# A change to a kernel

A Trainium2 kernel in raw Bass for eight cores. Each change is traced through the code before it is run; then its result is given, and at the end why.

## The inputs

From the reference program:

~~~python
D_MODEL = 1024
BATCH = 8
SEQ = 2048
DEPTH = 1
PLE_DIM = 256
D_FF = 2816
CONV_CH = 512
CONV_K = 3
SSM_WIDTH = 512
SSM_GROUP = 16
SSM_GROUPS = SSM_WIDTH // SSM_GROUP
SSM_STATE = 64
ALPHA = (2.0 * DEPTH) ** 0.25
BETA = (8.0 * DEPTH) ** -0.25
LN_EPS = 1e-5
IN_COLS = 3 * CONV_CH + SSM_WIDTH + 2 * D_MODEL
def setup_inputs(seed: int = 0) -> dict:
    key = jax.random.key(seed)
    ks = jax.random.split(key, 40)
    f32 = jnp.float32
    nrm = lambda k, shape, s: (jax.random.normal(k, shape, f32) * s)
    L = DEPTH
    def gain(k):
        return 1.0 + nrm(k, (L, D_MODEL), 0.01)
    def bias(k, n=D_MODEL):
        return nrm(k, (L, n), 0.01)
    n_idx = jnp.arange(SSM_STATE, dtype=f32)
    lam_re = -0.5 + nrm(ks[20], (L, SSM_GROUPS, SSM_STATE), 0.01)
    lam_im = math.pi * n_idx[None, None, :] + nrm(ks[21], (L, SSM_GROUPS, SSM_STATE), 0.01)
    log_step = jax.random.uniform(ks[22], (L, SSM_GROUPS), f32,
                                  math.log(0.001), math.log(0.1))
    return {
        "x": jax.random.normal(ks[0], (BATCH, SEQ, D_MODEL), f32),
        "p": jax.random.normal(ks[1], (DEPTH, BATCH, SEQ, PLE_DIM), f32),
        "ffn1_w_in": nrm(ks[2], (L, D_MODEL, 2 * D_FF), D_MODEL ** -0.5),
        "ffn1_w_out": nrm(ks[3], (L, D_FF, D_MODEL), BETA * D_FF ** -0.5),
        "ln1_g": gain(ks[4]),
        "ln1_b": bias(ks[5]),
        "mix_w_in": nrm(ks[6], (L, D_MODEL, IN_COLS), D_MODEL ** -0.5),
        "conv_w": nrm(ks[7], (L, CONV_K, CONV_CH), CONV_K ** -0.5),
        "conv_b": bias(ks[8], CONV_CH),
        "conv_w_out": nrm(ks[9], (L, CONV_CH, D_MODEL), BETA * CONV_CH ** -0.5),
        "ssm_lam_re": lam_re,
        "ssm_lam_im": lam_im,
        "ssm_log_step": log_step,
        "ssm_b_re": nrm(ks[23], (L, SSM_GROUPS, SSM_STATE, SSM_GROUP), (2.0 * SSM_GROUP) ** -0.5),
        "ssm_b_im": nrm(ks[24], (L, SSM_GROUPS, SSM_STATE, SSM_GROUP), (2.0 * SSM_GROUP) ** -0.5),
        "ssm_c_re": nrm(ks[25], (L, SSM_GROUPS, SSM_GROUP, SSM_STATE), (2.0 * SSM_STATE) ** -0.5),
        "ssm_c_im": nrm(ks[26], (L, SSM_GROUPS, SSM_GROUP, SSM_STATE), (2.0 * SSM_STATE) ** -0.5),
        "ssm_d": nrm(ks[27], (L, SSM_GROUPS, SSM_GROUP), 1.0),
        "ssm_w_glu": nrm(ks[28], (L, SSM_WIDTH, 2 * D_MODEL), BETA * SSM_WIDTH ** -0.5),
        "mix_w_out": nrm(ks[29], (L, D_MODEL, D_MODEL), BETA * D_MODEL ** -0.5),
        "ln2_g": gain(ks[10]),
        "ln2_b": bias(ks[11]),
        "ffn2_w_in": nrm(ks[12], (L, D_MODEL, 2 * D_FF), D_MODEL ** -0.5),
        "ffn2_w_out": nrm(ks[13], (L, D_FF, D_MODEL), BETA * D_FF ** -0.5),
        "ln3_g": gain(ks[14]),
        "ln3_b": bias(ks[15]),
        "ple_w_in": nrm(ks[16], (L, PLE_DIM, D_MODEL), BETA * PLE_DIM ** -0.5),
        "ple_w_gate": nrm(ks[17], (L, D_MODEL, D_MODEL), D_MODEL ** -0.5),
        "ln4_g": gain(ks[18]),
        "ln4_b": bias(ks[19]),
    }
~~~

## The kernel

This version passes the check below. Parts that the changes do not touch are left out, as marked.

~~~python
import math
from contextlib import ExitStack
import numpy as np
import concourse.bass as bass
import concourse.mybir as mybir
from concourse.bass_utils import run_bass_kernel_spmd
F32 = mybir.dt.float32
BF16 = mybir.dt.bfloat16
U8 = mybir.dt.uint8
AF = mybir.ActivationFunctionType
ALU = mybir.AluOpType
D = 1024
SEQ = 2048
DFF = 2816
NF = DFF // 128
NJ = NF // 2
PLE = 256
ALPHA = 2.0 ** 0.25
EPS = 1e-5
NCORES = 8
PT_AFTER = (31, 32, 33, 34)
TP_AFTER = (35, 37, 39, 41)
NM = 6
MIX_UNITS = [(ft, th) for ft in range(8) for th in range(2)]
WCH = [(0, 6), (6, 12), (12, 17), (17, 22)]
KB = 1024
def chunk_of(k):
    return [i for i, (a, b) in enumerate(WCH) if a <= k < b][0]
def mixer_order():
    def cc(ct):
        return [("cc", ct, th) for th in range(2)]
    def cb(ct):
        return [("cb", ct, th) for th in range(2)]
    gc = [("gc", ft, th) for ft in range(NM) for th in range(2)]
    out = [("su", s) for s in range(8)] + cc(0) + [("ut", q) for q in range(4)]
    out += [("cc", 1, 0), ("e", 0), ("cc", 1, 1), ("e", 1), ("cb", 0, 0), ("e", 2), ("cb", 0, 1), ("e", 3)]
    out += cc(2) + cb(1) + cc(3) + cb(2) + cb(3) + gc[:5]
    out += [("y", 0), gc[5], ("y", 1), gc[6], ("y", 2), gc[7], ("y", 3), gc[8], ("st", 0), gc[9], ("st", 1), gc[10]]
    out += [("st", 2), ("st", 3), gc[11]]
    for ft, th in MIX_UNITS:
        if ft >= NM:
            out.append(("gc", ft, th))
        out += [("gs", ft, th), ("ga", ft, th)]
    return out
def psum_order():
    out = []
    for m in range(2):
        for st in range(2):
            for j in range(NJ):
                for f in (2 * j, 2 * j + 1):
                    for th in range(2):
                        out.append(("f", m, st, f, th))
                        if m == 0 and st == 0 and 2 * f + th in PT_AFTER:
                            out.append(("pt", PT_AFTER.index(2 * f + th)))
                        if m == 0 and st == 0 and 2 * f + th in TP_AFTER:
                            out.append(("tp", TP_AFTER.index(2 * f + th)))
            for s in range(9):
                if s < 8:
                    out.append(("o", m, st, s))
                if s > 0:
                    out.append(("t", m, 1 + 2 * st, s - 1))
            if st == 0:
                out += [(k[0], m) + k[1:] for k in mixer_order()]
                for s in range(10):
                    if s < 8:
                        out.append(("mo", m, s))
                    if s > 1:
                        out.append(("t", m, 2, s - 2))
        out += [(k, m, s) for s in range(8) for k in ("pg", "pe")]
    return out
PSN = {k: i for i, k in enumerate(psum_order())}
def weight_order():
    out = []
    for m in range(2):
        for st in range(2):
            out += [("f", m, st, j) for j in range(NJ)]
            if st == 0:
                out += [("su", m), ("cc", m, 0), ("cb", m), ("cc", m, 1)] + [("gc", m, q) for q in range(3)]
                out += [("gs", m, q) for q in range(3)] + [("gc", m, 3), ("gs", m, 3)]
        out += [("pg", m, hf) for hf in range(2)]
    return out
WKEYS = weight_order()
WN = {k: i for i, k in enumerate(WKEYS)}
def last_use_of_weights(key):
    if key[0] == "f":
        return ("f", key[1], key[2], 2 * key[3] + 1, 1)
    if key[0] == "cc":
        return ("cc", key[1], 2 * key[2] + 1, 1)
    if key[0] == "su":
        return ("su", key[1], 7)
    if key[0] == "cb":
        return ("cb", key[1], 3, 1)
    if key[0] == "gc":
        return ("gc", key[1], 2 * key[2] + 1, 1)
    if key[0] == "gs":
        return ("ga", key[1], 2 * key[2] + 1, 1)
    return ("pg", key[1], 7)
def tile_no(m, ln, s):
    return (m * 4 + ln) * 8 + s
def build_program():
    nc = bass.Bass("TRN2", target_bir_lowering=False)
    es = ExitStack()
    def din(name, shape):
        return nc.dram_tensor(name, list(shape), F32, kind="ExternalInput").ap()
# ... lines 105 to 123 left out
    cs_d = nc.dram_tensor("phasors", [128, 2, 16, 128], F32).ap()
    out_d = nc.dram_tensor("out", [SEQ, D], F32, kind="ExternalOutput").ap()
    OFF = {}
    cur = 0
    for name, nbytes in (("X", 32 * KB), ("XT", 16 * KB), ("GB", 8 * KB), ("R1", 44 * KB), ("R2", 44 * KB),
                         ("R3", 24 * KB), ("S5C", 24 * KB), ("MISC", 16000)):
        OFF[name] = cur
        cur += nbytes
    arena = es.enter_context(nc.sbuf_tensor("arena", [128, cur], U8))
    def view(off, dtype, shape):
        n = 1
        for s in shape:
            n *= s
        a = arena[:, off:off + n * (4 if dtype == F32 else 2)].bitcast(dtype)
        if len(shape) == 1:
            return a
        names = " ".join("d%d" % i for i in range(len(shape)))
        kw = {"d%d" % i: shape[i] for i in range(len(shape) - 1)}
        return a.rearrange("p (%s) -> p %s" % (names, names), **kw)
    mo = OFF["MISC"]
    def misc(shape, dtype=F32):
        nonlocal mo
        n = 1
        for s in shape:
            n *= s
        v = view(mo, dtype, shape)
        mo = (mo + n * (4 if dtype == F32 else 2) + 63) // 64 * 64
        return v
    R1o, R2o = OFF["R1"], OFF["R2"]
    X = view(OFF["X"], F32, [8, 1024])
    XT = view(OFF["XT"], BF16, [8, 1024])
    GB = view(OFF["GB"], F32, [2, 1024])
    H = view(R1o, BF16, [NF, 1024])
    WOUT = view(R2o, BF16, [NF, 1024])
    WS = [view(OFF["R3"] + 8 * KB * i, BF16, [4096]) for i in range(3)]
    WS8 = [w.rearrange("p (k c) -> p k c", k=8) for w in WS]
    TOEP = view(OFF["S5C"], BF16, [32, 128])
    PT = view(OFF["S5C"] + 8 * KB, BF16, [32, 2, 64])
    QB = view(OFF["S5C"] + 16 * KB, BF16, [16, 2, 128])
    CSP = view(OFF["S5C"], F32, [2, 16, 129])
    IDF = misc([128])
    IDB = misc([128], BF16)
    XBo = mo
    MASK4 = misc([512])
    PWR = misc([2, 16, 8])
    mo = max(mo, XBo + 4 * KB)
    XB = [view(XBo + 2 * KB * i, BF16, [1024]) for i in range(2)]
    CW = misc([4, 4])
    VH = misc([4, 8])
    SC = misc([16, 2])
    RHO = misc([16])
    P128 = misc([2, 16])
    CT = misc([2, 16, 2])
    DSK = misc([32])
    LNS = [misc([6]) for _ in range(2)]
    HALFPI = misc([1])
    VV1o = mo
    SM = misc([22, 16])
    PW = misc([2, 16, 9])
    mo = VV1o + 4160
    TO = mo
    TMPA = [misc([512]) for _ in range(2)]
    EPS4 = misc([1])
    EPS1 = misc([1])
    EPS16 = misc([1])
    MHALF = misc([1])
    assert mo <= OFF["MISC"] + 16000
    GBs = view(OFF["GB"], F32, [6, 16, 16])
    PN = view(OFF["X"], F32, [16, 2, 128])
    QN = view(OFF["X"] + 16 * KB, F32, [16, 2, 128])
    PNB = view(OFF["X"] + 16 * KB, BF16, [16, 2, 128])
    TMASK = view(OFF["X"] + 24 * KB, F32, [2, 4, 128])
    TA = view(R2o, F32, [16, 128])
    (LR, LI, LS, DT, AA, TH, MAG, ZR, ZI, T1, T2, T3, T4,
     AR, DEN, WR, WI, ER, NI, IR, II) = [SM[:, i, :] for i in range(21)]
    CS = view(R1o, F32, [2, 16, 128])
    SU4 = view(R1o + 16 * KB, BF16, [32, 8, 16])
    UT = view(R1o + 24 * KB, BF16, [32, 128])
    V = view(R1o + 32 * KB, F32, [16, 2, 128])
    TR = [view(R1o + 48 * KB + 4 * KB * i, F32, [4, 2, 128]) for i in range(2)]
    SBF = view(R1o + 56 * KB, BF16, [16, 2, 128])
    CBZ = view(R1o + 64 * KB, BF16, [4, 1024])
    VV = [view(R1o + 72 * KB, F32, [8, 129]), view(VV1o, F32, [8, 129])]
    ZZ = [view(R1o + 72 * KB + 4160 + 4 * KB * i, F32, [8, 128]) for i in range(2)]
    M1 = [view(R1o + o * KB, F32, [1024]) for o in (16, 20, 72, 76, 80, 84)]
    WMO = view(R1o, BF16, [8, 1024])
    MT = [view(R1o + 24 * KB + 4 * KB * i, F32, [2, 512]) for i in range(2)]
    MG = view(R1o + 32 * KB, BF16, [8, 1024])
    STM = view(R1o + 48 * KB, BF16, [8, 512])
    ST_ = view(R1o + 56 * KB, BF16, [4, 1024])
    WPI = view(R1o + 24 * KB, BF16, [2, 1024])
    PTT = view(R1o + 8 * KB, BF16, [2, 1024])
    EEp = [view(R1o + 12 * KB + 4 * KB * i, F32, [1024]) for i in range(2)]
    T_LN = [view(TO, F32, [1024])] * 3 + [view(R1o + 20 * KB, F32, [1024])]
    PSALL = es.enter_context(nc.psum_tensor("psall", [128, 4096], F32))
    def bank(key, h=0):
        b = 2 * (PSN[key] % 4) + h
        return PSALL[:, 512 * b:512 * b + 512]
    def pair(key):
        b = 2 * (PSN[key] % 4)
        return PSALL[:, 512 * b:512 * b + 1024]
    def sem(name):
        return es.enter_context(nc.semaphore(name))
    s_full = sem("psum_full")
    s_free = [sem("psum_free%d" % i) for i in range(4)]
    s_x = [sem("x_loaded%d" % i) for i in range(8)]
    s_out = [sem("out_stored%d" % i) for i in range(8)]
    s_gb = sem("gb_loaded")
    s_p = sem("p_loaded")
    s_wpi = sem("ple_w_in_loaded")
    s_xt = [sem("xt_loaded%d" % i) for i in range(2)]
# ... lines 235 to 244 left out
    s_a = sem("act_steps")
# ... lines 246 to 259 left out
    def full(eng, key):
        eng.wait_ge(s_full, PSN[key] + 1)
    def free(ins, key):
        ins.then_inc(s_free[PSN[key] % 4], 1)
    def wait_freed(eng, key):
        eng.wait_ge(s_free[PSN[key] % 4], PSN[key] // 4 + 1)
    x_v = x_d.rearrange("(m c s) d -> m c s d", m=2, s=8)
    o_v = out_d.rearrange("(m c s) d -> m c s d", m=2, s=8)
    def sp_program(sp):
        sp.dma_start(out=SM[:, 0:3, :].rearrange("p a b -> p (a b)"), in_=lam_d).then_inc(s_par, 16)
        sp.dma_start(out=GBs[:, 0:4, :, :].rearrange("p a b c -> p (a b c)"), in_=bc_d).then_inc(s_bc, 16)
        sp.dma_start(out=DSK, in_=dsk_d).then_inc(s_bc, 16)
        sp.dma_start(out=CW.rearrange("p a b -> p (a b)"), in_=cw_d).then_inc(s_bc, 16)
        sp.wait_ge(s_pw, 1)
        sp.dma_start(out=cs_d, in_=CSP[:, :, :, 0:128]).then_inc(s_cs[0], 16)
# ... lines 275 to 296 left out
    def pool_program(pool):
# ... lines 298 to 303 left out
        def slot_of(key):
            n = WN[key]
            if n >= 3:
                full(pool, last_use_of_weights(WKEYS[n - 3]))
            return n % 3
        def load(key, src):
            i = slot_of(key)
            n = 3072 if key[0] == "gc" else 4096
            pool.dma_start(out=WS[i][:, 0:n], in_=src).then_inc(s_ws[i], 16)
        def load_wout(st, ci):
            a, b = WCH[ci]
            pool.dma_start(out=WOUT[:, a:b, :], in_=wo_d[st][:, a:b, :]).then_inc(s_wo[ci], 16)
        def load_xt(m, th):
            pool.dma_start(out=XT[:, :, th * 512:(th + 1) * 512],
                           in_=xt_d[m, th].rearrange("p (k c) -> p k c", k=8)).then_inc(s_xt[th], 16)
        def rstd(m, ln, s):
            n = tile_no(m, ln, s)
            st = LNS[n % 2]
            pool.wait_ge(s_var, n + 1)
            pool.tensor_tensor(st[:, 5:6], st[:, 3:4], MHALF, ALU.pow).then_inc(s_rstd, 1)
# ... lines 324 to 328 left out
        for m in range(2):
            for st in range(2):
                for j in range(NJ):
                    if j + 3 < NJ:
                        load(("f", m, st, j + 3), wi_d[st][j + 3])
                    if j % 2 == 0 and j < 8:
                        if j == 0 and st == 0 and m == 1:
                            full(pool, ("o", 0, 1, 7))
                        if j == 0 and st == 1:
                            full(pool, ("mo", m, 7))
                        ci = j // 2 if m + st > 0 else (1, 2, 3, 0)[j // 2]
                        if m + st == 0 and ci == 0:
                            pool.wait_ge(s_ptdv, 2)
                        load_wout(st, ci)
# ... lines 343 to 379 left out
    def pe_program(pe):
        order = iter(psum_order())
        def take(key):
            assert next(order) == key, key
            n = PSN[key]
            if n >= 4:
                pe.wait_ge(s_free[n % 4], n // 4)
        def weights(key):
            i = WN[key] % 3
            pe.wait_ge(s_ws[i], 16 * (WN[key] // 3 + 1))
            return i
        def transposes(m, ln, s):
            key = ("t", m, ln, s)
            n = tile_no(m, ln - 1, s)
            pe.wait_ge(s_xb, 24 * m + 8 * (ln - 1) + s + 1)
            take(key)
            psb = bank(key).bitcast(BF16)
            for k in range(8):
                ins = pe.transpose(psb[:, k * 128:(k + 1) * 128], XB[n % 2][:, k * 128:(k + 1) * 128], IDB)
            ins.then_inc(s_full, 1)
# ... lines 400 to 436 left out
        def tables_pt(q):
            if q == 0:
                pe.wait_ge(s_ptdv, 1)
            take(("pt", q))
            for i in range(8):
                gp, ri = 4 * q + i // 2, i % 2
                ins = pe.transpose(pair(("pt", q))[:, i * 128:(i + 1) * 128], PN[:, gp, ri, :], IDF)
            ins.then_inc(s_full, 1)
        def tables_tp(q):
            if q == 0:
                pe.wait_ge(s_ptan, 5)
            take(("tp", q))
            for par in range(2):
                sl = slice(par * 64, (par + 1) * 64)
                for gpl in range(4):
                    gp = 4 * q + gpl
                    for ri in range(2):
                        ins = pe.matmul(bank(("tp", q), par)[:, gpl * 128:(gpl + 1) * 128], lhsT=PNB[sl, gp, ri, :],
                                        rhs=QB[sl, gp, ri, :], start=ri == 0, stop=ri == 1)
            ins.then_inc(s_full, 1)
        def mixer(m):
            for key in mixer_order():
# ... lines 459 to 484 left out
                elif kind == "ut":
                    q = key[1]
                    if q == 0:
                        for s in range(4, 8):
                            wait_freed(pe, ("su", m, s))
                    take(full_key)
                    psb = b0.bitcast(BF16)
# ... lines 492 to 494 left out
                elif kind == "e":
                    q = key[1]
                    wait_freed(pe, ("ut", m, q))
                    take(full_key)
                    for gpl in range(4):
# ... lines 500 to 505 left out
                elif kind == "gc":
# ... lines 507 to 511 left out
                    if ft == 0 and th == 0:
                        for i in range(4):
                            wait_freed(pe, ("cb", m, 2 + i // 2, i % 2))
                    take(full_key)
                    for k in range(8):
# ... lines 517 to 533 left out
                elif kind == "st":
                    kt = key[1]
                    wait_freed(pe, ("y", m, kt))
                    take(full_key)
                    psb = b0.bitcast(BF16)
                    for t in range(8):
                        ins = pe.transpose(psb[:, t * 128:(t + 1) * 128], STM[:, t, kt * 128:(kt + 1) * 128], IDB)
                elif kind == "gs":
                    ft, th = key[1:]
                    hs = slice(th * 512, (th + 1) * 512)
                    w = WS[weights(("gs", m, ft // 2))][:, 2048 * (ft % 2):2048 * (ft % 2) + 2048]
                    wgs = w[:, 0:1024].rearrange("p (k c) -> p k c", k=8)
                    wga = w[:, 1024:1536].rearrange("p (k c) -> p k c", k=4)
                    wgb = w[:, 1536:2048].rearrange("p (k c) -> p k c", k=4)
                    take(full_key)
                    for k in range(8):
                        pe.matmul(b0, lhsT=wgs[:, k, :], rhs=XT[:, k, hs], start=k == 0, stop=k == 7)
                    if ft == 0 and th == 0:
                        for kt in range(4):
                            wait_freed(pe, ("st", m, kt))
                    for k in range(4):
                        ins = pe.matmul(b1, lhsT=wgb[:, k, :], rhs=ST_[:, k, hs], start=k == 0, stop=k == 3)
                else:
                    take(full_key)
                    for k in range(4):
                        ins = pe.matmul(b0, lhsT=wga[:, k, :], rhs=ST_[:, k, hs], start=k == 0, stop=k == 3)
                ins.then_inc(s_full, 1)
            pe.wait_ge(s_wmo, 16 * (m + 1))
            for s in range(10):
                if s < 8:
                    key = ("mo", m, s)
                    if s % 4 == 0:
                        pe.wait_ge(s_tm, 16 * m + 15 + s // 4)
# ... lines 567 to 601 left out
    def act_program(act):
        def evac_t(m, ln, s):
            key = ("t", m, ln, s)
            full(act, key)
            free(act.activation(out=XT[:, :, s * 128:(s + 1) * 128],
                                in_=bank(key).bitcast(BF16).rearrange("p (a b) -> p a b", a=8), func=AF.Copy), key)
        def square(m, l, s, src_key):
            n = tile_no(m, l, s)
            if src_key is None:
                act.wait_ge(s_z4, 8 * m + s + 1)
            else:
                wait_freed(act, src_key)
            if s >= 2 and l < 3:
                full(act, ("t", m, l + 1, s - 2))
            act.activation(out=XB[n % 2], in_=X[:, s, :], func=AF.Square, accum_out=LNS[n % 2][:, 4:5]).then_inc(s_sq, 1)
        def cast(m, l, s):
            n = tile_no(m, l, s)
            act.wait_ge(s_y, n + 1)
            act.activation(out=XB[n % 2], in_=X[:, s, :], func=AF.Copy).then_inc(s_xb, 1)
        def tables_pt(q):
            key = ("pt", q)
            full(act, key)
            if q == 0:
                act.wait_ge(s_cs[0], 16)
            for i in range(4):
                gp = 4 * q + i
                ins = act.activation(out=PT[:, 2 * gp:2 * gp + 2, :, :],
                                     in_=pair(key)[:, i * 256:(i + 1) * 256].rearrange(
                                         "p (ri par n) -> p par ri n", ri=2, par=2), func=AF.Copy)
            free(ins, key)
        def tables_cast(i):
            if i < 2:
                act.wait_ge(s_ptdv, 2)
                act.activation(out=QB[:, 8 * i:8 * i + 8], in_=QN[:, 8 * i:8 * i + 8], func=AF.Copy).then_inc(s_ptan, 1)
            else:
                act.wait_ge(s_ptan, 4)
                for h in range(2):
                    ins = act.activation(out=PNB[:, 8 * h:8 * h + 8], in_=PN[:, 8 * h:8 * h + 8], func=AF.Copy)
                ins.then_inc(s_ptan, 1)
        def ffn(m, st):
            for f in range(NF):
                for th in range(2):
                    u = 2 * f + th
                    if m == 0 and st == 0 and u == 1:
                        act.wait_ge(s_par, 16)
                        act.activation(out=DT, in_=LS, func=AF.Exp).then_inc(s_ptan, 1)
                    if m == 0 and st == 0 and u == 2:
                        act.wait_ge(s_v, 2)
                        act.activation(out=MAG, in_=AA, func=AF.Exp)
                        act.activation(out=RHO, in_=AA, func=AF.Exp, scale=8.0)
                        act.activation(out=ER, in_=AA, func=AF.Exp, scale=-8.0)
                        act.activation(out=ZI, in_=TH, func=AF.Sin, scale=1.0 / 32)
                        act.activation(out=ZR, in_=TH, func=AF.Sin, scale=1.0 / 32, bias=HALFPI).then_inc(s_ptan, 1)
                    key = ("f", m, st, f, th)
                    full(act, key)
                    if u >= 2:
                        wait_freed(act, ("f", m, st, (u - 2) // 2, th))
                    act.activation(out=TMPA[u % 2], in_=bank(key, 0), func=AF.Silu).then_inc(s_silu, 1)
                    if m == 0 and st == 0 and u in PT_AFTER:
                        tables_pt(PT_AFTER.index(u))
                        if u - PT_AFTER[0] < 3:
                            tables_cast(u - PT_AFTER[0])
            for s in range(8):
                square(m, 2 * st, s, ("o", m, st, s))
                if s > 0:
                    evac_t(m, 1 + 2 * st, s - 1)
                cast(m, 2 * st, s)
            evac_t(m, 1 + 2 * st, 7)
        def mixer(m):
            for key in mixer_order():
                kind, full_key = key[0], (key[0], m) + key[1:]
                b0, b1 = bank(full_key, 0), bank(full_key, 1)
                if kind == "su" and key[1] % 2 == 0:
                    full(act, full_key)
                    free(act.activation(out=SU4[:, :, key[1], :], in_=b0.rearrange("p (g j) -> p g j", g=32),
                                        func=AF.Copy), full_key)
                elif kind == "cc":
                    ct, th = key[1:]
                    u = 2 * ct + th
                    full(act, full_key)
                    if u >= 2:
                        wait_freed(act, ("cc", m, ct - 1, th))
                    act.activation(out=TMPA[th], in_=b1, func=AF.Copy).then_inc(s_silu, 1)
                    if th == 1:
                        wait_freed(act, ("cc", m, ct, 0))
                        wait_freed(act, ("cc", m, ct, 1))
                        if ct >= 2:
                            wait_freed(act, ("cb", m, ct - 2, 0))
                            wait_freed(act, ("cb", m, ct - 2, 1))
                        if m == 0 and ct == 0:
                            act.wait_ge(s_bc, 48)
                        act.activation(out=ZZ[ct % 2], in_=VV[ct % 2][:, :, 1:129], func=AF.Identity,
                                       bias=CW[:, ct, 3:4], scale=CW[:, ct, 2:3]).then_inc(s_z0, 1)
                elif kind == "ut" and key[1] % 2 == 0:
                    q = key[1]
                    full(act, full_key)
                    free(act.activation(out=UT[:, 8 * q:8 * q + 8, :].rearrange("p a b -> p (a b)"),
                                        in_=b0.bitcast(BF16), func=AF.Copy), full_key)
                elif kind == "gc":
                    ft, th = key[1:]
                    full(act, full_key)
                    if ft == 0:
                        wait_freed(act, ("cc", m, 3, th))
                    elif ft <= NM:
                        wait_freed(act, ("gc", m, ft - 1, th))
                    else:
                        act.wait_ge(s_tm, 16 * m + 2 * ft + th - 1)
                    act.activation(out=TMPA[th], in_=b0, func=AF.Tanh, scale=0.5).then_inc(s_sig, 1)
                elif kind == "y":
                    q = key[1]
                    full(act, full_key)
                    if q == 0:
                        act.wait_ge(s_sbf, 4 * m + 4)
                    for par in range(2):
                        ins = act.activation(
                            out=STM[:, :, 128 * q:128 * q + 128].rearrange("p t (g two i) -> p two g t i", two=2, i=16)[:, par],
                            in_=bank(full_key, par).rearrange("p (g t i) -> p g t i", g=4, t=8),
                            func=AF.Gelu_apprx_tanh)
                    free(ins, full_key)
                elif kind == "st" and key[1] % 2 == 0:
                    full(act, full_key)
                    if key[1] == 0:
                        full(act, ("y", m, 3))
                    free(act.activation(out=ST_[:, key[1], :], in_=b0.bitcast(BF16), func=AF.Copy), full_key)
                elif kind == "gs":
                    u = 2 * key[1] + key[2]
                    full(act, full_key)
                    if u >= 2:
                        act.wait_ge(s_tm, 16 * m + u - 1)
                    free(act.activation(out=MT[u % 2], in_=pair(full_key).rearrange("p (a b) -> p a b", a=2),
                                        func=AF.Tanh, scale=0.5), full_key)
            for s in range(8):
                square(m, 1, s, ("mo", m, s))
                if s > 1:
                    evac_t(m, 2, s - 2)
# ... lines 737 to 739 left out
        def ple(m):
            for s in range(8):
                key = ("pg", m, s)
                full(act, key)
                if s >= 2:
                    act.wait_ge(s_z4, 8 * m + s - 1)
                free(act.activation(out=EEp[s % 2], in_=pair(key), func=AF.Sigmoid), key)
                square(m, 3, s, None)
        act.wait_ge(s_const, 2)
# ... lines 749 to 753 left out
    def dve_program(dve):
        nv = 0
        def chain(ins):
            nonlocal nv
            ins.then_inc(s_v, 1)
            nv += 1
            dve.wait_ge(s_v, nv)
        def tt(o, a, b, op):
            chain(dve.tensor_tensor(o, a, b, op))
        def ts(o, a, s1, s2, op0, op1=None):
            if s2 is None:
                chain(dve.tensor_scalar(o, a, s1, None, op0))
            else:
                chain(dve.tensor_scalar(o, a, s1, s2, op0, op1))
        def cp(o, a):
            chain(dve.tensor_copy(o, a))
        def ln(m, l, s, src, src_key, scal, eps):
            n = tile_no(m, l, s)
# ... lines 772 to 776 left out
            ins = dve.scalar_tensor_tensor(out=X[:, s, :], in0=X[:, s, :], scalar=scal, in1=src, op0=ALU.mult,
                                           op1=ALU.add, accum_out=st[:, 0:1])
            if src_key is None:
                ins.then_inc(s_z4, 1)
                dve.wait_ge(s_z4, 8 * m + s + 1)
            else:
                free(ins, src_key)
                wait_freed(dve, src_key)
            ts(st[:, 1:2], st[:, 0:1], -1.0 / 1024, None, ALU.mult)
            chain(dve.scalar_tensor_tensor(out=st[:, 2:3], in0=st[:, 1:2], scalar=st[:, 1:2], in1=eps, op0=ALU.mult,
                                           op1=ALU.subtract))
            if s == 0:
                dve.wait_ge(s_gb, 32 * (n // 8 + 1))
            chain(dve.scalar_tensor_tensor(out=T_LN[l], in0=X[:, s, :], scalar=st[:, 1:2], in1=GB[:, 0, :], op0=ALU.add,
                                           op1=ALU.mult))
            dve.wait_ge(s_sq, n + 1)
# ... lines 793 to 795 left out
            dve.scalar_tensor_tensor(out=X[:, s, :], in0=T_LN[l], scalar=st[:, 5:6], in1=GB[:, 1, :], op0=ALU.mult,
                                     op1=ALU.add).then_inc(s_y, 1)
        def prologue():
            dve.wait_ge(s_ptan, 1)
# ... lines 800 to 803 left out
            def square(n):
                for _ in range(n):
                    tt(T1, ZR, ZR, ALU.mult)
                    tt(T2, ZI, ZI, ALU.mult)
                    tt(T3, ZR, ZI, ALU.mult)
                    tt(ZR, T1, T2, ALU.subtract)
                    ts(ZI, T3, 2.0, None, ALU.mult)
            def unit_length():
                tt(T1, ZR, ZR, ALU.mult)
                tt(T2, ZI, ZI, ALU.mult)
                tt(T1, T1, T2, ALU.add)
                ts(T1, T1, -0.5, 1.5, ALU.mult, ALU.add)
                tt(ZR, ZR, T1, ALU.mult)
                tt(ZI, ZI, T1, ALU.mult)
            def cmul(orr, oi, ar, ai, br, bi, t1, t2):
                tt(orr, ar, br, ALU.mult)
                tt(t1, ai, bi, ALU.mult)
                tt(orr, orr, t1, ALU.subtract)
                tt(oi, ar, bi, ALU.mult)
                tt(t2, ai, br, ALU.mult)
                tt(oi, oi, t2, ALU.add)
            def doubling(tab, n, t):
                br = tab[:, 0, :, n:n + 1].broadcast_to([128, 16, n])
                bi = tab[:, 1, :, n:n + 1].broadcast_to([128, 16, n])
                cmul(tab[:, 0, :, n + 1:2 * n + 1], tab[:, 1, :, n + 1:2 * n + 1],
                     tab[:, 0, :, 1:n + 1], tab[:, 1, :, 1:n + 1], br, bi, t, t)
# ... lines 830 to 868 left out
            tt(IR, ZR, ER, ALU.mult)
            chain(dve.scalar_tensor_tensor(out=II, in0=ZI, scalar=-1.0, in1=ER, op0=ALU.mult, op1=ALU.mult))
            Lr, Li = PW[:, 0, :, 1], PW[:, 1, :, 1]
            ts(AR, Lr, -1.0, None, ALU.add)
            tt(T1, LR, LR, ALU.mult)
            tt(T2, LI, LI, ALU.mult)
            tt(DEN, T1, T2, ALU.add)
            chain(dve.reciprocal(DEN, DEN))
            yield
            tt(T1, AR, LR, ALU.mult)
            tt(T2, Li, LI, ALU.mult)
            tt(T1, T1, T2, ALU.add)
            tt(WR, T1, DEN, ALU.mult)
            tt(T1, Li, LR, ALU.mult)
# ... lines 883 to 886 left out
            def wide(x):
                return x.unsqueeze(2).broadcast_to([128, 16, 16])
# ... lines 889 to 892 left out
            def v4(ap):
                return ap.rearrange("p g (s j) -> p g s j", s=8)
            def pw_b(pw, ri):
                return pw[:, ri, :, :].unsqueeze(3).broadcast_to([128, 16, 8, 16])
            def bc_b(x):
                return x.unsqueeze(2).broadcast_to([128, 16, 8, 16])
# ... lines 899 to 901 left out
            PWQ = PW[:, :, :, 1:9]
# ... lines 903 to 911 left out
            yield
            dve.tensor_tensor(PNi, PNi, TA4, ALU.add).then_inc(s_ptdv, 1)
            dve.wait_ge(s_ptdv, 1)
            cmul(BBr, BBi, Cre, Cim, wide(IR), wide(II), TAs, TAs)
# ... lines 916 to 928 left out
        def tables_tp(q):
            key = ("tp", q)
            full(dve, key)
            msk = MASK4.rearrange("p (a b) -> p a b", a=4).unsqueeze(1).broadcast_to([128, 2, 4, 128])
            tt(TMASK, pair(key).rearrange("p (a b c) -> p a b c", a=2, b=4), msk, ALU.mult)
            for gpl in range(4):
                for par in range(2):
                    g = 2 * (4 * q + gpl) + par
                    ins = dve.scalar_tensor_tensor(out=TOEP[:, g, :], in0=IDF, scalar=DSK[:, g:g + 1],
                                                   in1=TMASK[:, par, gpl, :], op0=ALU.mult, op1=ALU.add)
            free(ins, key)
            wait_freed(dve, key)
        def ffn(m, st):
            steps = prologue() if m == 0 and st == 0 else iter(())
            for f in range(NF):
                for th in range(2):
# ... lines 945 to 947 left out
                    dve.wait_ge(s_silu, (2 * m + st) * 44 + 8 * (m + st) + u + 1)
                    free(dve.tensor_tensor(H[:, f, th * 512:(th + 1) * 512], TMPA[u % 2], bank(key, 1), ALU.mult), key)
                    next(steps, None)
                    if m == 0 and st == 0 and u == PT_AFTER[0] - 1:
                        assert next(steps, "end") == "end"
                    if m == 0 and st == 0 and u in TP_AFTER:
                        tables_tp(TP_AFTER.index(u))
            for s in range(8):
                ln(m, 2 * st, s, pair(("o", m, st, s)), ("o", m, st, s), 2 * ALPHA, EPS4)
        def rotate_in(m, q):
            key = ("e", m, q)
            g4 = slice(4 * q, 4 * q + 4)
            cr = CS[:, 0, g4, :].unsqueeze(2).broadcast_to([128, 4, 2, 128])
            ci = CS[:, 1, g4, :].unsqueeze(2).broadcast_to([128, 4, 2, 128])
            e = pair(key).rearrange("p (g r b) -> p g r b", g=4, r=2)
            full(dve, key)
            if q == 0:
                dve.wait_ge(s_cs[1], 16 * (m + 1))
            tt(TR[0], e, cr, ALU.mult)
            free(dve.tensor_tensor(TR[1], e, ci, ALU.mult), key)
            wait_freed(dve, key)
            tt(V[:, g4, 0, :], TR[0][:, :, 0, :], TR[1][:, :, 1, :], ALU.add)
            tt(V[:, g4, 1, :], TR[0][:, :, 1, :], TR[1][:, :, 0, :], ALU.subtract)
            for gp in range(4 * q, 4 * q + 4):
                for ri in range(2):
                    ins = dve.tensor_tensor_scan(V[:, gp, ri, :], V[:, gp, ri, :], RHO[:, gp:gp + 1].broadcast_to([128, 128]),
                                                 SC[:, gp, ri:ri + 1], ALU.add, ALU.mult)
            chain(ins)
        def rotate_out(m, q):
            g4 = slice(4 * q, 4 * q + 4)
            cr = CS[:, 0, g4, 1:128].unsqueeze(2).broadcast_to([128, 4, 2, 127])
            ci = CS[:, 1, g4, 1:128].unsqueeze(2).broadcast_to([128, 4, 2, 127])
            v = V[:, g4, :, 0:127]
            t0, t1 = TR[0][:, :, :, 0:127], TR[1][:, :, :, 0:127]
            tt(t0, v, cr, ALU.mult)
            tt(t1, v, ci, ALU.mult)
            cp(SBF[:, g4, :, 0], SC[:, g4, :])
            tt(SBF[:, g4, 0, 1:128], t0[:, :, 0, :], t1[:, :, 1, :], ALU.subtract)
            dve.tensor_tensor(SBF[:, g4, 1, 1:128], t0[:, :, 1, :], t1[:, :, 0, :], ALU.add).then_inc(s_sbf, 1)
            dve.wait_ge(s_sbf, 4 * m + q + 1)
        def carry(m):
            last = V[:, :, :, 127]
            tt(CT[:, 0], last, P128[:, 0, :].unsqueeze(2).broadcast_to([128, 16, 2]), ALU.mult)
            tt(CT[:, 1], last, P128[:, 1, :].unsqueeze(2).broadcast_to([128, 16, 2]), ALU.mult)
            tt(SC[:, :, 0], CT[:, 0, :, 0], CT[:, 1, :, 1], ALU.subtract)
            tt(SC[:, :, 1], CT[:, 0, :, 1], CT[:, 1, :, 0], ALU.add)
        def conv(m, ct):
            v, z = VV[ct % 2], ZZ[ct % 2]
            for th in range(2):
                wait_freed(dve, ("cc", m, ct, th))
            cp(v[:, :, 0], VH[:, ct, :])
            dve.wait_ge(s_z0, 4 * m + ct + 1)
            w1, w0 = CW[:, ct, 1:2], CW[:, ct, 0:1]
            for o, i, w in ((z[:, 1:8, :], v[:, 0:7, 1:129], w1), (z[:, 0, :], v[:, 7, 0:128], w1),
                            (z[:, 2:8, :], v[:, 0:6, 1:129], w0), (z[:, 0:2, :], v[:, 6:8, 0:128], w0)):
                chain(dve.scalar_tensor_tensor(out=o, in0=i, scalar=w, in1=o, op0=ALU.mult, op1=ALU.add))
            cp(VH[:, ct, :], v[:, :, 128])
        def mixer(m):
            for key in mixer_order():
                kind, full_key = key[0], (key[0], m) + key[1:]
                b0, b1 = bank(full_key, 0), bank(full_key, 1)
                if kind == "su" and key[1] % 2 == 1:
                    full(dve, full_key)
                    free(dve.tensor_copy(SU4[:, :, key[1], :], b0.rearrange("p (g j) -> p g j", g=32)), full_key)
                elif kind == "cc":
                    ct, th = key[1:]
                    full(dve, full_key)
                    dve.wait_ge(s_silu, (2 * m + 1) * 44 + 8 * m + 2 * ct + th + 1)
                    free(dve.tensor_tensor(VV[ct % 2][:, 4 * th:4 * th + 4, 1:129], b0.rearrange("p (a b) -> p a b", a=4),
                                           TMPA[th].rearrange("p (a b) -> p a b", a=4), ALU.mult), full_key)
                elif kind == "ut" and key[1] % 2 == 1:
                    q = key[1]
                    full(dve, full_key)
                    free(dve.tensor_copy(UT[:, 8 * q:8 * q + 8, :].rearrange("p a b -> p (a b)"), b0.bitcast(BF16)), full_key)
                    if q == 3:
                        conv(m, 0)
                elif kind == "e":
                    rotate_in(m, key[1])
                    if key[1] == 1:
                        conv(m, 1)
                elif kind == "cb":
                    ct, th = key[1:]
                    full(dve, full_key)
                    free(dve.tensor_tensor(CBZ[:, ct, th * 512:(th + 1) * 512], b0,
                                           ZZ[ct % 2][:, 4 * th:4 * th + 4, :].rearrange("p a b -> p (a b)"), ALU.mult), full_key)
                    if (ct, th) in ((1, 0), (1, 1), (2, 0), (2, 1)):
                        rotate_out(m, 2 * ct - 2 + th)
                    if (ct, th) == (1, 1):
                        conv(m, 2)
                    if (ct, th) == (2, 0):
                        conv(m, 3)
                    if (ct, th) == (3, 0):
                        carry(m)
                elif kind == "gc":
                    ft, th = key[1:]
                    full(dve, full_key)
                    dve.wait_ge(s_sig, 16 * m + 2 * ft + th + 1)
                    if ft < NM:
                        o = M1[ft][:, th * 512:(th + 1) * 512]
                    else:
                        o = TMPA[th]
                    free(dve.scalar_tensor_tensor(out=o, in0=TMPA[th], scalar=1.0, in1=b1, op0=ALU.add, op1=ALU.mult),
                         full_key)
                elif kind == "st" and key[1] % 2 == 1:
                    full(dve, full_key)
                    if key[1] == 1:
                        full(dve, ("y", m, 3))
                    free(dve.tensor_copy(ST_[:, key[1], :], b0.bitcast(BF16)), full_key)
                elif kind == "ga":
                    ft, th = key[1:]
                    t2, t3 = MT[(2 * ft + th) % 2][:, 0, :], MT[(2 * ft + th) % 2][:, 1, :]
                    wait_freed(dve, ("gs", m, ft, th))
                    full(dve, full_key)
                    free(dve.scalar_tensor_tensor(out=t3, in0=t3, scalar=1.0, in1=b0, op0=ALU.add, op1=ALU.mult), full_key)
                    wait_freed(dve, full_key)
                    chain(dve.scalar_tensor_tensor(out=t2, in0=t2, scalar=1.0, in1=t3, op0=ALU.add, op1=ALU.mult))
                    m1 = M1[ft][:, th * 512:(th + 1) * 512] if ft < NM else TMPA[th]
                    wait_freed(dve, ("gc", m, ft, th))
                    dve.scalar_tensor_tensor(out=MG[:, ft, th * 512:(th + 1) * 512], in0=m1, scalar=2.0, in1=t2,
                                             op0=ALU.mult, op1=ALU.add).then_inc(s_tm, 1)
            for s in range(8):
                ln(m, 1, s, pair(("mo", m, s)), ("mo", m, s), 4 * ALPHA, EPS16)
        def ple(m):
            for s in range(8):
                key = ("pe", m, s)
                full(dve, key)
                wait_freed(dve, ("pg", m, s))
                free(dve.tensor_tensor(EEp[s % 2], pair(key), EEp[s % 2], ALU.mult), key)
                wait_freed(dve, key)
                ln(m, 3, s, EEp[s % 2], None, ALPHA, EPS1)
        dve.memset(IDF, 1.0)
# ... lines 1079 to 1083 left out
        dve.memset(MHALF, -0.5)
        dve.memset(VH, 0.0)
        dve.memset(SC, 0.0).then_inc(s_const, 1)
        dve.wait_ge(s_idf, 2)
# ... lines 1088 to 1100 left out
_NC_CACHE = {}
def kernel(**inputs):
# ... lines 1103 to 1107 left out
    def rows(a):
        return a.reshape(-1, 128, a.shape[1]).transpose(1, 0, 2)
    def flat(a, lead):
        return np.ascontiguousarray(a).reshape(a.shape[:lead] + (-1,))
    def by_state(a):
        return a.reshape((16, 2, 64) + a.shape[2:]).transpose((1, 2, 0) + tuple(range(3, a.ndim + 1))).reshape(
            (128, 16) + a.shape[2:])
# ... lines 1115 to 1126 left out
    def per_ft(parts, q):
        return np.concatenate([flat(a[:, :, c0 + 128 * ft:c0 + 128 * ft + 128], 1) for ft in (2 * q, 2 * q + 1)
                               for a, c0 in parts], axis=1)
    shared["mix_w_g_conv"] = np.stack([per_ft(((mwi, 2048), (cwo, 0)), q) for q in range(4)])
# ... lines 1131 to 1138 left out
    shared["ssm_d"] = np.ascontiguousarray(np.tile(f["ssm_d"].T, (8, 1)))
# ... lines 1140 to 1153 left out
~~~

## The check

Each version is built for the chip and then run in the instruction-level simulator with its race detector on. The run must end, and the outputs must be finite and agree with the reference within bounds. A version can fail by a data race, a semaphore race, a deadlock, NaN or inf, wrong values, a read of memory that it has not written, or a refusal by the build. The simulator fills memory that was never written with NaN and refuses most reads of bytes that still belong to an earlier tile.

## Change 1, to the kernel above

~~~diff
--- before.py
+++ after.py
@@ -33,10 +33,9 @@
         return [("cb", ct, th) for th in range(2)]
     gc = [("gc", ft, th) for ft in range(NM) for th in range(2)]
     out = [("su", s) for s in range(8)] + cc(0) + [("ut", q) for q in range(4)]
-    out += [("cc", 1, 0), ("e", 0), ("cc", 1, 1), ("e", 1), ("cb", 0, 0), ("e", 2), ("cb", 0, 1), ("e", 3)]
-    out += cc(2) + cb(1) + cc(3) + cb(2) + cb(3) + gc[:5]
-    out += [("y", 0), gc[5], ("y", 1), gc[6], ("y", 2), gc[7], ("y", 3), gc[8], ("st", 0), gc[9], ("st", 1), gc[10]]
-    out += [("st", 2), ("st", 3), gc[11]]
+    out += cc(1) + cb(0) + [("e", 0)] + cc(2) + cb(1) + [("e", 1)] + cc(3) + cb(2) + [("e", 2)] + cb(3) + [("e", 3)]
+    out += gc[:7] + [("y", 0), gc[7], ("y", 1), gc[8], ("y", 2), gc[9], ("y", 3), gc[10]]
+    out += [("st", 0), ("st", 1), gc[11], ("st", 2), ("st", 3)]
     for ft, th in MIX_UNITS:
         if ft >= NM:
             out.append(("gc", ft, th))
@@ -169,7 +168,7 @@
     mo = max(mo, XBo + 4 * KB)
     XB = [view(XBo + 2 * KB * i, BF16, [1024]) for i in range(2)]
     CW = misc([4, 4])
-    VH = misc([4, 8])
+    VH = misc([2, 4, 2])
     SC = misc([16, 2])
     RHO = misc([16])
     P128 = misc([2, 16])
@@ -177,10 +176,10 @@
     DSK = misc([32])
     LNS = [misc([6]) for _ in range(2)]
     HALFPI = misc([1])
-    VV1o = mo
+    ZZ1o = mo
     SM = misc([22, 16])
     PW = misc([2, 16, 9])
-    mo = VV1o + 4160
+    mo = ZZ1o + 4160
     TO = mo
     TMPA = [misc([512]) for _ in range(2)]
     EPS4 = misc([1])
@@ -203,8 +202,8 @@
     TR = [view(R1o + 48 * KB + 4 * KB * i, F32, [4, 2, 128]) for i in range(2)]
     SBF = view(R1o + 56 * KB, BF16, [16, 2, 128])
     CBZ = view(R1o + 64 * KB, BF16, [4, 1024])
-    VV = [view(R1o + 72 * KB, F32, [8, 129]), view(VV1o, F32, [8, 129])]
-    ZZ = [view(R1o + 72 * KB + 4160 + 4 * KB * i, F32, [8, 128]) for i in range(2)]
+    VV = [view(R1o + 72 * KB + 5 * KB * i, F32, [10, 128]) for i in range(2)]
+    ZZ = [view(R1o + 82 * KB, F32, [8, 128]), view(ZZ1o, F32, [8, 128])]
     M1 = [view(R1o + o * KB, F32, [1024]) for o in (16, 20, 72, 76, 80, 84)]
     WMO = view(R1o, BF16, [8, 1024])
     MT = [view(R1o + 24 * KB + 4 * KB * i, F32, [2, 512]) for i in range(2)]
@@ -671,7 +670,7 @@
             for key in mixer_order():
                 kind, full_key = key[0], (key[0], m) + key[1:]
                 b0, b1 = bank(full_key, 0), bank(full_key, 1)
-                if kind == "su" and key[1] % 2 == 0:
+                if kind == "su":
                     full(act, full_key)
                     free(act.activation(out=SU4[:, :, key[1], :], in_=b0.rearrange("p (g j) -> p g j", g=32),
                                         func=AF.Copy), full_key)
@@ -690,9 +689,15 @@
                             wait_freed(act, ("cb", m, ct - 2, 1))
                         if m == 0 and ct == 0:
                             act.wait_ge(s_bc, 48)
-                        act.activation(out=ZZ[ct % 2], in_=VV[ct % 2][:, :, 1:129], func=AF.Identity,
+                        v = VV[ct % 2]
+                        act.activation(out=v[:, 0:2, 1:128], in_=v[:, 8:10, 0:127], func=AF.Copy)
+                        act.activation(out=v[:, 0:2, 0], in_=VH[:, m, ct, :], func=AF.Copy)
+                        if m == 0:
+                            act.activation(out=VH[:, 1, ct, :], in_=v[:, 8:10, 127], func=AF.Copy).then_inc(s_a, 1)
+                            act.wait_ge(s_a, ct + 1)
+                        act.activation(out=ZZ[ct % 2], in_=v[:, 2:10, :], func=AF.Identity,
                                        bias=CW[:, ct, 3:4], scale=CW[:, ct, 2:3]).then_inc(s_z0, 1)
-                elif kind == "ut" and key[1] % 2 == 0:
+                elif kind == "ut":
                     q = key[1]
                     full(act, full_key)
                     free(act.activation(out=UT[:, 8 * q:8 * q + 8, :].rearrange("p a b -> p (a b)"),
@@ -995,49 +1000,31 @@
             v, z = VV[ct % 2], ZZ[ct % 2]
             for th in range(2):
                 wait_freed(dve, ("cc", m, ct, th))
-            cp(v[:, :, 0], VH[:, ct, :])
             dve.wait_ge(s_z0, 4 * m + ct + 1)
-            w1, w0 = CW[:, ct, 1:2], CW[:, ct, 0:1]
-            for o, i, w in ((z[:, 1:8, :], v[:, 0:7, 1:129], w1), (z[:, 0, :], v[:, 7, 0:128], w1),
-                            (z[:, 2:8, :], v[:, 0:6, 1:129], w0), (z[:, 0:2, :], v[:, 6:8, 0:128], w0)):
-                chain(dve.scalar_tensor_tensor(out=o, in0=i, scalar=w, in1=o, op0=ALU.mult, op1=ALU.add))
-            cp(VH[:, ct, :], v[:, :, 128])
+            for r, k in ((1, 1), (0, 0)):
+                chain(dve.scalar_tensor_tensor(out=z, in0=v[:, r:r + 8, :], scalar=CW[:, ct, k:k + 1], in1=z,
+                                               op0=ALU.mult, op1=ALU.add))
         def mixer(m):
             for key in mixer_order():
                 kind, full_key = key[0], (key[0], m) + key[1:]
                 b0, b1 = bank(full_key, 0), bank(full_key, 1)
-                if kind == "su" and key[1] % 2 == 1:
-                    full(dve, full_key)
-                    free(dve.tensor_copy(SU4[:, :, key[1], :], b0.rearrange("p (g j) -> p g j", g=32)), full_key)
-                elif kind == "cc":
+                if kind == "cc":
                     ct, th = key[1:]
                     full(dve, full_key)
                     dve.wait_ge(s_silu, (2 * m + 1) * 44 + 8 * m + 2 * ct + th + 1)
-                    free(dve.tensor_tensor(VV[ct % 2][:, 4 * th:4 * th + 4, 1:129], b0.rearrange("p (a b) -> p a b", a=4),
+                    free(dve.tensor_tensor(VV[ct % 2][:, 2 + 4 * th:6 + 4 * th, :], b0.rearrange("p (a b) -> p a b", a=4),
                                            TMPA[th].rearrange("p (a b) -> p a b", a=4), ALU.mult), full_key)
-                elif kind == "ut" and key[1] % 2 == 1:
-                    q = key[1]
-                    full(dve, full_key)
-                    free(dve.tensor_copy(UT[:, 8 * q:8 * q + 8, :].rearrange("p a b -> p (a b)"), b0.bitcast(BF16)), full_key)
-                    if q == 3:
-                        conv(m, 0)
                 elif kind == "e":
                     rotate_in(m, key[1])
-                    if key[1] == 1:
-                        conv(m, 1)
                 elif kind == "cb":
                     ct, th = key[1:]
+                    if ct == 0 and th == 0:
+                        conv(m, 0)
                     full(dve, full_key)
                     free(dve.tensor_tensor(CBZ[:, ct, th * 512:(th + 1) * 512], b0,
                                            ZZ[ct % 2][:, 4 * th:4 * th + 4, :].rearrange("p a b -> p (a b)"), ALU.mult), full_key)
-                    if (ct, th) in ((1, 0), (1, 1), (2, 0), (2, 1)):
-                        rotate_out(m, 2 * ct - 2 + th)
-                    if (ct, th) == (1, 1):
-                        conv(m, 2)
-                    if (ct, th) == (2, 0):
-                        conv(m, 3)
-                    if (ct, th) == (3, 0):
-                        carry(m)
+                    if th == 1 and ct < 3:
+                        conv(m, ct + 1)
                 elif kind == "gc":
                     ft, th = key[1:]
                     full(dve, full_key)
@@ -1048,6 +1035,10 @@
                         o = TMPA[th]
                     free(dve.scalar_tensor_tensor(out=o, in0=TMPA[th], scalar=1.0, in1=b1, op0=ALU.add, op1=ALU.mult),
                          full_key)
+                    if ft < 4 and th == 1:
+                        rotate_out(m, ft)
+                    if ft == 3 and th == 1:
+                        carry(m)
                 elif kind == "st" and key[1] % 2 == 1:
                     full(dve, full_key)
                     if key[1] == 1:
~~~

### Trace

1. The diff, hunk by hunk.
   - `mixer_order`: `e` is spread among the `cc`/`cb` pairs, and `y` now starts after `gc[:7]`. This also changes `psum_order`, so every PSUM bank pair in the mixer.
   - `VH` becomes [2, 4, 2], 64 bytes instead of 128.
   - `VV1o` becomes `ZZ1o`, with the same 4160 bytes reserved.
   - `VV` becomes two [10, 128] buffers at R1+72K and R1+77K; `ZZ[0]` sits at R1+82K and `ZZ[1]` in MISC.
   - ACT takes all `su` and `ut`. At `cc` it also fills rows 0:2 of `v` and saves `VH`, using `s_a`.
   - DVE: `conv` shrinks to two instructions; the calls of `conv`, `rotate_out` and `carry` move.

2. Convolution indexing. `VV[ct % 2][:, 2 + 4 * th:6 + 4 * th, :]` puts position s in row s+2: th=0 fills rows 2..5, th=1 rows 6..9.
   - Rows 0 and 1 must hold positions 6 and 7 of the preceding block. `v[:, 0:2, 1:128]` from `v[:, 8:10, 0:127]` does that.
   - Column 0 comes from `VH[:, m, ct, :]`, which is the memset zero for m=0 and the saved `v[:, 8:10, 127]` for m=1.
   - `r, k` of (1, 1) reads rows 1..8, one step back; (0, 0) reads rows 0..7, two steps back. The old weights and lags are reproduced. Both sides of the column copies are [128, 2], so the shapes agree.

3. Are rows 8:10 complete when ACT reads them? `wait_freed(act, ("cc", m, ct, 0))` and the same for th=1 precede the copies, and the DVE products carry those increments. ACT's last instruction increments `s_z0`, which `conv` awaits; ACT is a strict FIFO by the Trainium skill's ScalarE queue description in "TensorE: Matmul & The Clock Gate". The saved halo additionally has `act.wait_ge(s_a, ct + 1)`, values 1..4 in m=0. No other printed line increments `s_a`; any use in left-out lines is unknown.

4. Reuse of `VV` and `ZZ`. DVE executes conv(0) at `cb(0,0)`, conv(1) after `cb(0,1)`, conv(2) after `cb(1,1)` and conv(3) after `cb(2,1)`.
   - `cc(2)` rewrites `VV[0]` after conv(0); `cc(3)` rewrites `VV[1]` after conv(1).
   - ACT at ct=2 waits for `cb(0)` freed, so both conv(0)'s reads of rows 0:2 and cb(0)'s reads of `ZZ[0]` are finished. ct=3 has the same guard with `cb(1)`.
   - conv(3) needs `s_z0` at 4m+4, from ACT's `cc(3,1)`, which precedes `cb(2)` in the order. This part makes progress.

5. Addresses. [10, 128] F32 is 5120 bytes, so `VV` spans 72K..77K and 77K..82K, and `ZZ[0]` 82K..86K, inside the 88K of R1 and R2. `ZZ[1]` uses 4096 of 4160 bytes. MISC does not grow.
   - `M1[2..5]` cover 72K..88K and are written at gc(2,0) and later, after every `cb` on DVE.
   - `SM` and `PW` under `ZZ[1]` served the prologue; ACT first writes there at `cc(1,1)`, after DVE has freed that pair.

6. The moved `su` and `ut` copies. ACT now frees all eight `su` and four `ut`. PE's `wait_freed` on `su` 4..7 and on each `ut` still names semaphores that these instructions increment through `free`. The removed DVE copies leave no printed wait without a producer.

7. Moved `rotate_out`. Its buffers are `CS`, `V`, `SC`, `TR` and `SBF`. `TR` occupies R1+48K..56K, exactly where `STM` is written by ACT at `y`. What now guards `STM` against the later `TR` use? The unchanged lines `if q == 0:` and `act.wait_ge(s_sbf, 4 * m + 4)` do: ACT may write `STM` only after four rotate_outs. The data hazard is therefore covered, but the wait has to be reachable.

8. Who supplies `s_sbf` = 4 for m=0? Each `rotate_out` ends in `.then_inc(s_sbf, 1)`, and its own `dve.wait_ge(s_sbf, 4 * m + q + 1)` confirms one increment per call. The calls now come from `if ft < 4 and th == 1: rotate_out(m, ft)`.
   - `gc` index is 2·ft+th. q=0 runs after gc[1] = (0,1), q=1 after gc[3] = (1,1), q=2 after gc[5] = (2,1), q=3 after gc[7] = (3,1).
   - Thus `s_sbf` reaches 4 only once DVE has handled gc[7].

9. Does DVE need ACT for gc[7]? Yes: `dve.wait_ge(s_sig, 16 * m + 2 * ft + th + 1)` is 0+6+1+1 = 8. ACT increments `s_sig` once per `gc`, with the `AF.Tanh` activation.

10. ACT's position follows `mixer_order`: `gc[:7] + [("y", 0), gc[7], ...]`.
    - After gc[0] to gc[6], `s_sig` = 7.
    - ACT then takes `("y", 0)`: `full(act, full_key)`, then `s_sbf` >= 4. DVE has run rotate_outs 0, 1 and 2, so `s_sbf` = 3.
    - ACT's tanh for gc[7] stands behind this wait in its own instruction stream, so `s_sig` stays 7.
    - DVE passes gc[6] = (3,0), which calls no `rotate_out`, and blocks at gc[7] on `s_sig` >= 8.

11. Can anything break the cycle? PE could only fill the gc[7] banks, and that gives DVE no `s_sig`. Even if PE never fills `y` 0, ACT stops one line earlier in the same place, before gc[7]. In the old order, rotate_outs ran at `cb(1,*)` and `cb(2,*)`, before any `gc`, so the wait was satisfiable. Here ACT waits for DVE's fourth rotate_out, and DVE waits for ACT's eighth tanh.

12. Remaining places. `carry(m)` follows rotate_out(m, 3), so `SC` is read before it is updated. `CS` is now read until gc[7], and `WMO` overlays it at R1+0..16K; the wait before that load lies in the left-out part of `pool_program`, so a race there is undecided. Weight slots still follow their last uses: `cc` chunk 0 ends at `cc(1,1)`, `cb` at `cb(3,1)`.

13. Weighing. The convolution rewrite closes on indices, buffers and waits. The possible `WMO` hazard depends on unseen lines. The cycle between `s_sbf` >= 4 on ACT and `s_sig` >= 8 on DVE is formed on every schedule in the first mixer pass. The forecast is a hang in mixer m=0 at `("y", 0)`.

Verdict before the run: it deadlocks (chance of passing: 3 in 100).

### Result

The version deadlocked.

~~~text
DeadlockException: Deadlock detected!
simulate(): machine quiescent with 5 timeline(s) still parked — deadlock:
  Core 0: DVE waits for ACT, ACT waits for DVE.
  Core 0: DVE is stuck at I-10752 (EventSemaphore, just before kernel.py:1036): sigmoid_done (Sem154) is 7 and must be >= 8. ACT I-8911 (Activation, kernel.py:714) would add 1, but comes 5 instructions after I-8906, where ACT is stuck; 24 more instructions would add to it.
  Core 0: ACT is stuck at I-8906 (EventSemaphore, just before kernel.py:721): sbf_done (Sem152) is 3 and must be >= 4. DVE I-10762 (TensorTensor, kernel.py:991) would add 1, but comes 10 instructions after I-10752, where DVE is stuck; 4 more instructions would add to it.
  Core 0: PL is stuck at I-205 (EventSemaphore, just before kernel.py:354): sbf_done (Sem152) is 3 and must be >= 4. DVE I-10762 (TensorTensor, kernel.py:991) would add 1, but comes 10 instructions after I-10752, where DVE is stuck; 4 more instructions would add to it.
  Core 0: PE is stuck at I-2410 (EventSemaphore, just before kernel.py:529): psum_free3 (Sem104) is 26 and must be >= 27. ACT I-8908 (Activation, kernel.py:721) would add 1, but comes 2 instructions after I-8906, where ACT is stuck; 95 more instructions would add to it.
  Core 0: SP is stuck at I-66 (EventSemaphore, just before kernel.py:286): ln_done (Sem147) is 8 and must be >= 16. DVE I-10942 (TensorScalarPtr, kernel.py:801) would add 1, but comes 190 instructions after I-10752, where DVE is stuck; 55 more instructions would add to it.
~~~

## Trying a fix

Steps 8 to 11 found it: ACT at `("y", 0)` holds `sbf_done` 3 of 4, while DVE at gc[7] holds `sigmoid_done` 7 of 8. PL, PE and SP wait behind them. The repair must place gc[7] before `y`; reordering keeps the new `rotate_out` places.

~~~diff
--- before.py
+++ after.py
@@ -35,5 +35,5 @@
     out = [("su", s) for s in range(8)] + cc(0) + [("ut", q) for q in range(4)]
     out += cc(1) + cb(0) + [("e", 0)] + cc(2) + cb(1) + [("e", 1)] + cc(3) + cb(2) + [("e", 2)] + cb(3) + [("e", 3)]
-    out += gc[:7] + [("y", 0), gc[7], ("y", 1), gc[8], ("y", 2), gc[9], ("y", 3), gc[10]]
+    out += gc[:8] + [("y", 0), gc[8], ("y", 1), gc[9], ("y", 2), gc[10], ("y", 3)]
     out += [("st", 0), ("st", 1), gc[11], ("st", 2), ("st", 3)]
     for ft, th in MIX_UNITS:
~~~

ACT now issues the eighth tanh before `("y", 0)`, so DVE reaches rotate_out 3 and `s_sbf` gets to 4 in both passes. All twelve `gc` keys still occur once, and PSUM positions follow `psum_order`. `STM` stays guarded. The remaining risk is a race hidden behind the hang, such as the `WMO` load over `CS`; the message shows PL waiting for `sbf_done` 4 there, which likely covers it. A pass is expected. Chance of passing: 88 in 100.

The patched version passed the check.

The run confirms that gc[7] ahead of `("y", 0)` ends the hang, and that no race was hidden behind it in the simulator; the patched version was not run on a chip. The patch cures the fault and gives up the `gc` entry between `("y", 3)` and `("st", 0)`. "Must place gc[7] before `y`" is too strong: earlier `rotate_out` calls would also serve. "Gets to 4 in both passes" is false: `4 * m + 4` is 8 for m=1. What PL's wait guards was guessed from left-out lines.

## Why change 1 failed

The rule comes from the code: two in-order streams deadlock when each waits for an increment that only an instruction behind the other's wait can supply. Before the change the four `rotate_out` calls ran at `cb` (1,0) to (2,1), ahead of every `gc`, so the unchanged wait at `y` could be met. A chip would hang too; the Trainium skill's "Debugging Trainium Hangs" lists unsatisfiable semaphore waits as a cause.

The trace in hindsight. The forecast was right. Steps 8 to 10 decided it.

Step 1 is false in "every PSUM bank pair in the mixer": the eight `su`, `cc(0)`, four `ut`, `cc(1,0)` and gc[:5] keep their positions, as does the tail after `MIX_UNITS` starts, because the list keeps its length.

Step 3 rests on strict FIFO for the completion of ACT's earlier copies, an inference beyond the queue wording.

Step 12 left the `WMO` overlay open on unseen lines. PL's wait for `sbf_done` is likely that load's guard; the patched version keeps the same late `CS` reads and passed.

Step 5 is false if "ACT first writes there" is read by address: ACT had already written `DT`, `MAG`, `ER`, `ZI` and `ZR` in `SM` during the first `ffn`. It holds for the first write of `ZZ[1]`.

Step 11 is too narrow in saying that PE could only fill the gc[7] banks: `y` 0 has PSN 107 and PE waits for its pair at `y` 2, so PE had passed gc[7], `y` 1 and gc[8], though none of these gives DVE the missing `s_sig`.

To carry over. When a producer call moves to a later entry of a shared work order, or a wait for it to an earlier one, find the entry at which its last increment now happens, and check that no engine which must feed that entry waits for the full count at an earlier one.
